# A change to a kernel

A Trainium2 kernel in raw Bass. Each change is traced through the code before it is run; then its result is given, and at the end why.

## The inputs

From the reference program:

~~~python
D_MODEL = 1024
BATCH = 1
SEQ = 1024
DEPTH = 1
DEC_BATCH = 8
DEC_SEQ = 4
PAST_LEN = 256
PAGE_SIZE = 128
SSM_WIDTH = D_MODEL // 2
SSM_GROUP_CH = 16
N_SSM_GROUPS = SSM_WIDTH // SSM_GROUP_CH
SSM_STATE = 64
HEAD_DIM = 64
HEADS_PER_GROUP = D_MODEL // 256
WINDOWS = (128, 512, 2048)
DILATIONS = (1, 4, 16)
N_ATTN_GROUPS = len(WINDOWS)
ATTN_QKV_WIDTH = N_ATTN_GROUPS * HEADS_PER_GROUP * HEAD_DIM
ATTN_OUT_WIDTH = HEADS_PER_GROUP * HEAD_DIM
IN_PROJ_WIDTH = SSM_WIDTH + 3 * ATTN_QKV_WIDTH
N_EXPERT_GROUPS = 4
EXPERTS_PER_GROUP = 8
N_EXPERTS = N_EXPERT_GROUPS * EXPERTS_PER_GROUP
TOP_K_IN_GROUP = 2
EXPERT_FF = D_MODEL // 4
RMS_EPS = 1e-6
NEG_INF = -1e30
kernel_name = "hybrid_s5_dilated_attn_hmoe_step"
~~~

The reference program's inputs, by name, type and shape:

~~~text
x_prompt: float32 [1, 1024, 1024]
x_sample: float32 [8, 4, 1024]
cache_k_w128: float32 [1, 8, 128, 4, 64]
cache_v_w128: float32 [1, 8, 128, 4, 64]
cache_k_w512: float32 [1, 8, 256, 4, 64]
cache_v_w512: float32 [1, 8, 256, 4, 64]
cache_k_w2048: float32 [1, 8, 256, 4, 64]
cache_v_w2048: float32 [1, 8, 256, 4, 64]
state_ssm_re: float32 [1, 8, 32, 64]
state_ssm_im: float32 [1, 8, 32, 64]
c_prompt: float32 [1, 1024]
c_sample: float32 [8, 1024]
w_ada: float32 [1, 1024, 6144]
b_ada: float32 [1, 6144]
g_norm_mix: float32 [1, 1024]
g_norm_ffn: float32 [1, 1024]
g_final: float32 [1024]
w_in: float32 [1, 1024, 2816]
ssm_a_re: float32 [1, 32, 64]
ssm_a_im: float32 [1, 32, 64]
ssm_b_re: float32 [1, 32, 64, 16]
ssm_b_im: float32 [1, 32, 64, 16]
ssm_c_re: float32 [1, 32, 16, 64]
ssm_c_im: float32 [1, 32, 16, 64]
ssm_log_step: float32 [1, 32]
ssm_d: float32 [1, 512]
w_glu: float32 [1, 512, 512]
w_br_ssm: float32 [1, 512, 1024]
w_br_attn: float32 [1, 256, 1024]
w_mgate: float32 [1, 1024, 2048]
b_mgate: float32 [1, 2048]
w_out: float32 [1, 1024, 1024]
w_router_grp: float32 [1, 1024, 4]
b_router_grp: float32 [1, 4]
w_router_exp: float32 [1, 1024, 32]
b_router_exp: float32 [1, 32]
w_exp_gate: float32 [1, 32, 1024, 256]
w_exp_up: float32 [1, 32, 1024, 256]
w_exp_down: float32 [1, 32, 256, 1024]
~~~

## The kernel

This version passes the check below. Parts that the changes do not touch are left out, as marked.

~~~python
import math
from contextlib import ExitStack
import numpy as np
import concourse.bass as bass
from concourse import mybir
ALU = mybir.AluOpType
ACT = mybir.ActivationFunctionType
AX = mybir.AxisListType
F32 = mybir.dt.float32
I32 = mybir.dt.int32
U32 = mybir.dt.uint32
P = 128
D = 1024
KT = D // P
# ... lines 15 to 18 left out
TT = SEQ // P
NT = TT + 1
# ... lines 21 to 23 left out
GROUPS = 3
# ... lines 25 to 31 left out
NE, NG, EPG, FF = 32, 4, 8, 256
CHUNK = 32
# ... lines 34 to 40 left out
TILES = [0, 8, 1, 2, 3, 4, 5, 6, 7]
PARTS = [(0, 5), (5, 7), (7, 9)]
GSLOTS, DSLOTS = 5, 4
EPS = 1e-6
NEG = -1e30
RING = 4
WB = 256
# ... lines 48 to 51 left out
        self.sem, self.n = sem, 0
    def step(self, eng, ins):
        self.n += 1
        ins.then_inc(self.sem, 1)
        eng.wait_ge(self.sem, self.n)
def build(nc, I, O, scratch):
    ctx = ExitStack()
    with ctx:
# ... lines 60 to 62 left out
        def sem(name):
            if front_sems is not None:
                s = nc.alloc_semaphore(name)
                front_sems.append(s)
                return s
            return ctx.enter_context(nc.semaphore(name))
        ident = sb("ident", [P, P])
# ... lines 70 to 77 left out
        v_mem = sb("v_new", [P, 3 * WB])
# ... lines 79 to 82 left out
        big = sb("big", [P, 19584])
# ... lines 84 to 87 left out
        psum = ctx.enter_context(nc.psum_tensor("psum", [P, 8, 512], F32))
        bank = [psum[:, i, :] for i in range(8)]
# ... lines 90 to 161 left out
        with ExitStack() as st:
# ... lines 163 to 212 left out
            with nc.Block() as block:
                @block.sync
                def _(sp):
# ... lines 216 to 219 left out
                    for n, blk in enumerate(order):
# ... lines 221 to 228 left out
                        if n < KT:
                            sp.dma_start(ring[:, n % RING, :], w_ada[n * P:(n + 1) * P, 0:2 * D]).then_inc(s_w[n % RING], 16)
# ... lines 231 to 240 left out
                def _(pool):
# ... lines 242 to 249 left out
                    pool.dma_start(vec, I["b_ada"][0:1, 2 * D:6 * D].to_broadcast([1 + DEC_B, 4 * D])).then_inc(s_vin, 16)
                    pool.dma_start(g_vec, I["g_norm_ffn"][0:1, :].to_broadcast([1 + DEC_B, D])).then_inc(s_vin, 16)
                    def store_vector(v):
                        pool.wait_ge(s_vready, v + 1)
                        cols = slice(v * D, (v + 1) * D)
                        pool.dma_start(scratch["vector_p"][:, cols], vec[0:1, cols]).then_inc(s_vout, 16)
# ... lines 256 to 274 left out
                def _(pe):
# ... lines 276 to 281 left out
                    nc.tensor.transpose(bank[0][:, 256:336], p_rows[:, :], ident[0:80, 0:80]).then_inc(s_ct, 1)
# ... lines 283 to 470 left out
                def _(act):
# ... lines 472 to 491 left out
                    for e, u in enumerate(units):
                        if u[0] != "x" and units[e - 1][0] == "x":
# ... lines 494 to 496 left out
                            for k in range(1, KT, 2):
                                nc.scalar.activation(ht3[:, k, 0:SEQ], ht3[:, k, 0:SEQ], ACT.Identity,
                                                     bias=mod_t[:, k, 0:1], scale=gain1[:, k, 0:1]).then_inc(s_hma, 1)
                            for g in range(len(QK)):
                                act.wait_ge(s_pr, nth[g, "P1"])
                                nc.scalar.activation(quarter(g, 1, 0), bank_of(g, 0), ACT.Copy).then_inc(s_pa, 1)
# ... lines 503 to 507 left out
                                nc.scalar.activation(quarter(g, 0, 0), bank_of(g, 0), ACT.Copy).then_inc(s_pa, 1)
                            act.wait_ge(s_adt, 2)
                            for i, dst in enumerate((q_new, k_new)):
                                nc.scalar.activation(dst[:, :, :], bank[0][:, 6 * NS * i:6 * NS * (i + 1)].rearrange("p (c n) -> p c n", c=6),
                                                     ACT.Copy).then_inc(s_modv, 1)
                        if e + 3 in v_unit:
# ... lines 514 to 516 left out
                            nc.scalar.activation(v_tile[i % 4], token_cols(*v_strided[i], ht3), ACT.Copy).then_inc(s_vt, 1)
                        if e == len(units) - 3:
                            act.wait_ge(s_unit, last_unit["v", 1])
                            for t in range(2):
                                nc.scalar.activation(u_tile[t], ht3[:, :, t:SEQ:L], ACT.Copy).then_inc(s_tile, 1)
# ... lines 522 to 524 left out
                        if u[0] == "x":
                            _, t, hf = u
                            r = rows_of(t)
                            nc.scalar.activation(ht3[:, 4 * hf:4 * hf + 4, t * P:t * P + r],
                                                 bank[e % NB].rearrange("p (k n) -> p k n", k=4)[:, :, 0:r], ACT.Copy).then_inc(s_ev["act"], 1)
# ... lines 530 to 532 left out
                def _(dve):
# ... lines 534 to 561 left out
                    def normalise(part, tiles):
                        dve.wait_ge(s_ssq, part + 1)
                        cols = slice(tiles[0], tiles[-1] + 1)
                        V.tensor_scalar(ssq[:, cols], ssq[:, cols], 1.0 / D, EPS, ALU.mult, ALU.add).then_inc(s_ms, 1)
# ... lines 566 to 655 left out
                    def modulate_samples():
# ... lines 657 to 659 left out
                        V.tensor_tensor(h_s, h_s, mod_t[:, 0:8, 1:9].unsqueeze(3).to_broadcast(per_seq), ALU.add).then_inc(s_hmd, 1)
# ... lines 661 to 752 left out
        with ExitStack() as st:
# ... lines 754 to 760 left out
            with nc.Block() as block:
                @block.gpsimd
                def _(pool):
# ... lines 764 to 766 left out
                    for a, r in cleared:
                        pool.dma_start(scratch["expert_rows"][a:a + r, :], zeros[0:r, :]).then_inc(s_vst, 16)
# ... lines 769 to 919 left out
                def _(act):
                    A = nc.scalar
                    def copy_tile(t):
                        if t >= 2:
                            act.wait_ge(s_uu, t - 1)
                        A.activation(u_tile[t % 2], ht3[:, :, t:SEQ:L], ACT.Copy).then_inc(s_tile, 1)
                    for i in range(NU + 2):
# ... lines 927 to 937 left out
                        if 1 <= i <= NU:
                            for x in range(kb_before[i - 1], kb_before[i]):
                                if x % 2 == 0:
# ... lines 941 to 943 left out
                                    A.activation(pt_sb[:, (i - 1) % 2, x - kb_before[i - 1], :, :],
                                                 bank[4].rearrange("p (s c) -> p s c", s=HEADS), ACT.Copy).then_inc(s_pta, 1)
                        if i >= 2:
                            u = i - 2
                            act.wait_ge(s_pv, u + 1)
                            A.activation(o_sb[:, u % OB, :, 0:HD], bank[6][:, 0:WB].rearrange("p (h d) -> p h d", h=HEADS),
                                         ACT.Copy).then_inc(s_o, 1)
                        if i % 2 == 0 and 2 <= i < 2 * (TT - 1):
                            copy_tile(i // 2 + 1)
                        if U_STEPS <= i < NU:
# ... lines 954 to 960 left out
                            act.dma_start(scratch["gates"][u // 3, :, u % 3 * CW:(u % 3 + 1) * CW], g_att[:, u % GB, :]).then_inc(s_gst[u % GB], 16)
# ... lines 962 to 965 left out
                def _(sp):
# ... lines 967 to 985 left out
                    sp.dma_start(scratch["u_new"], u_s[:, :]).then_inc(s_us, 16)
# ... lines 987 to 1025 left out
        s_kc, s_vc = [sem(f"cache_k{g}_loaded") for g in range(GROUPS)], [sem(f"cache_v{g}_loaded") for g in range(GROUPS)]
# ... lines 1027 to 1051 left out
        with ExitStack() as st:
# ... lines 1053 to 1079 left out
            with nc.Block() as block:
                @block.sync
                def _(sp):
# ... lines 1083 to 1098 left out
                    for g in range(GROUPS):
# ... lines 1100 to 1105 left out
                        if g:
                            sp.wait_ge(s_or, g)
                            for h in range(HEADS):
                                sp.dma_start(scratch["att_rows"][SEQ:N, g - 1, h, :], d_sb[h * NS:(h + 1) * NS, :]).then_inc(s_ost, 16)
                    sp.wait_ge(s_or, GROUPS)
                    for h in range(HEADS):
                        sp.dma_start(scratch["att_rows"][SEQ:N, GROUPS - 1, h, :], d_sb[h * NS:(h + 1) * NS, :]).then_inc(s_ost, 16)
                    sp.wait_ge(s_clr, 1)
                    for m_, (_, t0, t1) in zip(merge, MERGE):
                        t1 = min(t1, TT)
                        sp.dma_start(m_[:, 0:t1 - t0].rearrange("p t g h d -> p t (g h d)"),
                                     scratch["att_rows"][t0 * P:t1 * P].rearrange("(t p) g h d -> p t (g h d)", p=P)).then_inc(s_all, 16)
                    sp.wait_ge(s_ost, 64 * GROUPS)
                    sp.dma_start(merge[1][0:NS, TT - 5].rearrange("p g h d -> p (g h d)"),
                                 scratch["att_rows"][SEQ:N].rearrange("n g h d -> n (g h d)")).then_inc(s_all, 16)
# ... lines 1121 to 1123 left out
                def _(pool):
                    G = nc.gpsimd
# ... lines 1126 to 1128 left out
                    G.memset(pt_z[1], 0.0).then_inc(s_zero, 1)
# ... lines 1130 to 1141 left out
                    G.tensor_tensor(ca_im, tmp, ca_im, ALU.subtract).then_inc(s_ca, 1)
                @block.tensor
                def _(pe):
# ... lines 1145 to 1159 left out
                    T_.transpose(bank[3][:, 0:48], par_rows[:, :], ident[0:48, 0:48]).then_inc(s_pt4, 1)
# ... lines 1161 to 1170 left out
                    for g in range(GROUPS):
# ... lines 1172 to 1200 left out
                        nc.tensor.transpose(bank[1][0:NS, 256:256 + P], p2[:, DK[g]:DK[g] + NS], ident[:, :]).then_inc(s_ptp, 1)
                        fill(f"values{g}")
                        pe.wait_ge(s_pte, g + 1)
                        pe.wait_ge(s_vc[g], 16 * (KB[g] if g < 2 else 16))
# ... lines 1205 to 1228 left out
                def _(dve):
# ... lines 1230 to 1241 left out
                    V.tensor_copy(par_rows[32:48, :].rearrange("p (r s) -> p r s", r=2),
                                  ls[32:48, :].unsqueeze(2).to_broadcast([16, 2, SSM_S])).then_inc(s_dtr, 1)
# ... lines 1244 to 1406 left out
                def _(act):
                    A = nc.scalar
                    done = [ATT_UNITS]
                    def finish(step):
                        for u in range(done[0], done[0] + FILL[step]):
# ... lines 1412 to 1417 left out
                            act.dma_start(scratch["gates"][u // 3, :, u % 3 * CW:(u % 3 + 1) * CW], g_sb[:, u % GB, :]).then_inc(s_gst[u % GB], 16)
# ... lines 1419 to 1429 left out
                    A.activation(sm[:, 6, :], sm[:, 3, :], ACT.Exp, scale=float(L)).then_inc(s_a4, 1)
# ... lines 1431 to 1445 left out
                    A.activation(small[1][:, :, :, :], small[0][:, :, :, :], ACT.Exp, scale=-1.0).then_inc(s_ex, 1)
# ... lines 1447 to 1471 left out
        def load_gates(sp, u):
            for i in range(2):
                sp.dma_start(sg[:, u % GL, i, :], scratch["gates"][8 * i + u % 8, :, u // 8 * CW:(u // 8 + 1) * CW]).then_inc(s_gl5[u % GL], 16)
        s_lgt, s_lgc, s_lgst = (sem("late_gate_in_psum"), sem("late_gate_ready"), [sem(f"late_gate_stored{i}") for i in range(2)])
        with ExitStack() as st:
# ... lines 1477 to 1489 left out
            with nc.Block() as block:
# ... lines 1491 to 1529 left out
                def _(pool):
                    G = nc.gpsimd
                    G.memset(us.rearrange("p g j c -> p (g j c)"), 0.0).then_inc(s_usz, 1)
                    G.memset(toe.rearrange("p g c -> p (g c)"), 0.0).then_inc(s_tz, 1)
                @block.scalar
                def _(act):
                    A = nc.scalar
                    late_done = [0]
                    def late(n):
                        for i in range(late_done[0], late_done[0] + n):
# ... lines 1540 to 1543 left out
                            A.activation(g_late[:, i % 2, :], bank[LATE_BANK[i]][:, 0:CW], ACT.Identity, bias=prm_t[:, 64 + x:65 + x]).then_inc(s_lgc, 1)
                            act.wait_ge(s_lgc, i + 1)
                            act.dma_start(scratch["gates"][x, :, j * CW:(j + 1) * CW], g_late[:, i % 2, :]).then_inc(s_lgst[i % 2], 16)
                        late_done[0] += n
                    for i in range(8):
                        act.wait_ge(s_ut, i + 1)
                        A.activation(u_t[:, 4 * i:4 * i + 4, 0:NCH], bank[i % 2].rearrange("p (g c) -> p g c", g=4), ACT.Copy).then_inc(s_ue, 1)
                    for i in range(8):
# ... lines 1552 to 1556 left out
                        if i == 2:
                            act.wait_ge(s_ust, 1)
                            A.activation(u_t[:, :, NCH:NCH + 16], bank[0].rearrange("p (g c) -> p g c", c=16), ACT.Copy).then_inc(s_ue, 1)
                    act.wait_ge(s_deye, 1)
                    def copy_w(n):
# ... lines 1562 to 1564 left out
                        A.activation(w_sb[:, n % 2, :, :], bank[4 + n % 2][:, 0:2 * P].rearrange("p (i c) -> p i c", i=2), ACT.Copy).then_inc(s_we, 1)
                    copy_w(0)
                    for n in range(SP2):
# ... lines 1568 to 1573 left out
                        A.activation(vs[:, :, n, :], src[:, :, NCH:136], ACT.Copy).then_inc(s_ve, 1)
# ... lines 1575 to 1595 left out
                def _(pe):
                    T_ = nc.tensor
                    late_done = [0]
                    def late(n):
                        for i in range(late_done[0], late_done[0] + n):
# ... lines 1601 to 1603 left out
                            if same:
                                pe.wait_ge(s_lgc, same[-1] + 1)
# ... lines 1606 to 1676 left out
                    for q in range(4):
# ... lines 1678 to 1680 left out
                        if q == 1:
                            pe.wait_ge(s_lgc, 12 + SCAN_FILL)
# ... lines 1683 to 1744 left out
                def _(dve):
# ... lines 1746 to 1762 left out
                    V.tensor_tensor(d_eye, d_row.rearrange("p (g c) -> p g c", g=SSM_G),
                                    ident[0:SSM_C, 0:SSM_C].unsqueeze(1).to_broadcast([SSM_C, SSM_G, SSM_C]), ALU.mult).then_inc(s_deye, 1)
# ... lines 1765 to 1822 left out
        VEC = ("gate1", "gain2", "shift2", "gate2")
        VEC_COL = {"gate1": 0, "shift2": D, "gain2": 2 * D, "gate2": 3 * D}
        u_flat = u_rows[:, :, :, :].rearrange("p g j c -> p (g j c)")
        row_p = {v: u_flat[:, i * D:(i + 1) * D] for i, v in enumerate(VEC)}
        row_s = {v: big[0:NS, o:o + D] for v, o in zip(VEC, (3136, 4160, 5184, 2112))}
        merged_t = big[:, 10560:19008].rearrange("p (k n) -> p k n", k=KT)
        x2 = h_t[:, 0:TT * D].rearrange("p (t d) -> p t d", t=TT)
# ... lines 1830 to 1838 left out
        def merge_sync(sp):
            for u in range(GL, 8 * CH):
# ... lines 1841 to 1845 left out
                if 8 <= u < 16:
                    v, x0 = VEC[(u - 8) // 2], VEC_COL[VEC[(u - 8) // 2]]
                    if u % 2 == 0:
                        sp.dma_start(row_p[v], scratch["vector_p"][:, x0:x0 + D].to_broadcast([P, D])).then_inc(s_vec[0], 16)
                    else:
                        sp.dma_start(row_s[v], scratch["vector_s"][:, x0:x0 + D]).then_inc(s_vec[1], 16)
# ... lines 1852 to 1871 left out
        def merge_vector(dve):
            V = nc.vector
            c = Counted(s_dve5)
            for u in range(8 * CH):
                m_, j = u % 8, u // 8
                tok = slice(j * CW, (j + 1) * CW)
# ... lines 1878 to 1890 left out
        w_top = sb("w_top", [P, 2, NT])
        blk_i = sb("expert_of_block", [1, OVB + 1], I32)
        ids = [sb(f"ids{i}", [P, NT]) for i in range(2)]
        ss5 = sb("ss5", [P, NT])
        row_bias = sb("router_bias", [P, NG + NE])
        limits = sb("expert_limits", [P, 3, NE])
# ... lines 1897 to 1902 stand in the diff
        ov_block = sb("overflow_block", [P, PAIRS, 2, OVB])
        w_gu_sb = [sb(f"w_gate_up{i}", [P, KT * 2 * FF]) for i in range(2)]
        seq, tri, ones = band_mask[:, 0:P], band_mask[:, P:2 * P], pair_mask[:, :]
        w_r = dec_mask[1][:, :].rearrange("p (k e) -> p k e", k=KT)
        h2_row = [big[:, 7232 + i * D:8256 + i * D] for i in range(2)]
        h2_t = big[:, 9280:10304].rearrange("p (k n) -> p k n", k=KT)
# ... lines 1909 to 1914 left out
        x_t = [u_flat[:, i * D:(i + 1) * D] for i in range(2)]
        y_e = [u_flat[:, 2 * D:3 * D], big[:, 3136:4160]]
        sil, hid, hid_t = ([big[:, 11328 + 512 * a + 256 * i:11584 + 512 * a + 256 * i] for i in range(2)] for a in range(3))
        l_gu, l_dn = w_gu[(NE - 1) % GSLOTS], w_dn[(NE - 1) % DSLOTS]
# ... lines 1919 to 1922 left out
        at = [0]
        def take(*shape):
            n = int(np.prod(shape))
            v = R[:, at[0]:at[0] + n]
            at[0] += n
# ... lines 1928 to 1933 left out
        logits = take(NT, NG + NE)
# ... lines 1935 to 1939 left out
        both, earlier = take(NT, NE), take(NT, NE)
# ... lines 1941 to 1966 left out
        s_rt, s_rb, s_xs5 = sem("router_w_loaded"), sem("router_b_loaded"), sem("x_sample_rows_again")
        s_op5, s_x2, s_sq5, s_m5, s_rt5, s_h2 = (sem("out_in_psum"), sem("x2_ready"), sem("x2_squares"), sem("x2_mean_square"),
                                                 sem("x2_root"), sem("h2_ready"))
        s_ht5, s_hc5, s_lg, s_lgc = (sem("h2_t_in_psum"), sem("h2_t_copied"), sem("logits_in_psum"), sem("logits_ready"))
        s_h2s = [sem(f"h2_rows_stored{i}") for i in range(2)]
# ... lines 1972 to 2015 left out
        loop_gate, loop_at = w_gu_sb[0][:, 0:D], w_gu_sb[0][:, D:D + NT * P].rearrange("p (t n) -> p t n", t=NT)
# ... lines 2017 to 2021 left out
        sq8 = ring_all[:, 0:D]
# ... lines 2023 to 2025 left out
        g_row = row_p["gate1"]
        def halves(x):
            return x.rearrange("p (f c) -> p f c", f=2)
        with nc.Block() as block:
            @block.sync
            def _(sp):
                merge_sync(sp)
                sp.wait_ge(s_mu, 8 * CH)
                sp.wait_ge(s_md, 8 * CH)
                for t in range(TT):
                    sp.dma_start(x2[:, t, :], I["x_prompt"][0, t * P:(t + 1) * P, :]).then_inc(s_xr5[min(t, 1)], 16)
                sp.dma_start(w_r[:, :, 0:NG], I["w_router_grp"][0].rearrange("(k p) e -> p k e", p=P)).then_inc(s_rt, 16)
                sp.dma_start(w_r[:, :, NG:NG + NE], I["w_router_exp"][0].rearrange("(k p) e -> p k e", p=P)).then_inc(s_rt, 16)
# ... lines 2039 to 2044 stand in the diff
                load_down(sp, 1)
                sp.wait_ge(s_op5, NT)
                load_gate_up(sp, 1)
                load_gate_up(sp, 2)
                sp.wait_ge(s_h2s[0], 16 * 5)
                sp.wait_ge(s_h2s[1], 16 * 4)
                sp.wait_ge(s_ht5, NT + 1)
                load_down(sp, 2)
                load_gate_up(sp, 3)
                sp.wait_ge(s_lg, NT)
# ... lines 2055 to 2059 left out
                for e in range(4, NE - 1):
                    if e + 1 < NE - 1:
# ... lines 2062 to 2065 left out
                sp.wait_ge(s_gup, LAST[NE - 1 - GSLOTS] + 1)
                sp.wait_ge(s_dn, LAST[NE - 1 - DSLOTS] + 1)
                turns = loop_turns(sp)
                with sp.Fori(0, turns) as n:
                    e = sp.value_load(blk_i[0:1, bass.ds(n, 1)], min_val=0, max_val=NE - 1)
                    for a, name in enumerate(("w_exp_gate", "w_exp_up")):
# ... lines 2072 to 2076 left out
                    for t in ADD_ORDER:
                        for rows, s_rows, row0 in ((gr, s_fa, 0), (gs, s_fb, TOKENS)):
                            sp.dma_start(rows[t][0:rows_of(t), :], scratch["expert_rows"][row0 + t * P:row0 + t * P + rows_of(t), :]).then_inc(s_rows[t], 16)
                    sp.wait_ge(s_ldn, n + 1)
                    for a, t in enumerate(ADD_ORDER):
# ... lines 2082 to 2087 left out
            def _(pool):
                G = nc.gpsimd
                c = Counted(s_pool6)
                G.iota(small_i, pattern=[[1, P]], base=0, channel_multiplier=0).then_inc(s_io6, 1)
                G.iota(ids_i[:, 0:1], pattern=[[0, 1]], base=TILES[0] * P, channel_multiplier=1).then_inc(s_io6, 1)
                G.iota(ids_i[:, 1:2], pattern=[[0, 1]], base=TILES[1] * P, channel_multiplier=1).then_inc(s_io6, 1)
                G.iota(ids_i[:, 2:NT], pattern=[[P, NT - 2]], base=TILES[2] * P, channel_multiplier=1).then_inc(s_io6, 1)
                c.step(pool, G.memset(tri, 1.0))
                c.step(pool, G.memset(ones, 1.0))
                G.affine_select(out=tri, in_=tri, compare_op=ALU.is_gt, fill=0.0, base=0,
                                pattern=[[1, P]], channel_multiplier=-1).then_inc(s_tri, 1)
                pool.wait_ge(s_op5, NT)
# ... lines 2100 to 2105 stand in the diff
                                         bounds_check=N - 1, oob_is_err=False).then_inc(s_xg[b % 2], 16)
                pool.wait_ge(s_h2s[0], 16 * 5)
                pool.wait_ge(s_h2s[1], 16 * 4)
                pool.wait_ge(s_map, 1)
                def scatter(b):
                    pool.wait_ge(s_dna, b + 1)
                    pool.wait_ge(s_dnd, b + 1)
                    G.indirect_dma_start(scratch["expert_rows"], bass.IndirectOffsetOnAxis(ap=row_i[:, b:b + 1], axis=0), y_e[b % 2], None,
# ... lines 2114 to 2125 left out
                def loop_block(n, column):
# ... lines 2127 to 2132 left out
                    nc.gpsimd.indirect_dma_start(lx, None, scratch["h2_rows"],
# ... lines 2134 to 2137 left out
                loop_block(0, slice(0, 1))
# ... lines 2139 to 2143 left out
            def _(pe):
# ... lines 2145 to 2147 left out
                    pe.wait_ge(s_w5[n], 16)
                pe.wait_ge(s_md, 8)
                def out_block(i, b):
                    t = TILES[i]
                    r = rows_of(t)
                    if b == 0 and i >= 2:
# ... lines 2154 to 2159 stand in the diff
                        m.then_inc(s_half5, 1)
                    if b == 3:
                        m.then_inc(s_op5, 1)
                def out_samples(i):
                    for k in range(KT):
                        for b in range(4):
# ... lines 2166 to 2168 left out
                    m.then_inc(s_op5, 1)
                def turn_h2(i):
                    r = rows_of(TILES[i])
                    pe.wait_ge(s_h2, i + 1)
                    if i >= 1:
                        pe.wait_ge(s_hc5, i)
                    for k in range(KT):
                        m = T_.transpose(bank[4 + k // 4][:, (k % 4) * P:(k % 4) * P + r], h2_row[i % 2][0:r, k * P:(k + 1) * P], ident[0:r, 0:r])
                    m.then_inc(s_ht5, 1)
                def route(i):
                    r = rows_of(TILES[i])
                    pe.wait_ge(s_hc5, i + 1)
                    if i == 0:
                        pe.wait_ge(s_rt, 32)
                    if i >= 1:
                        pe.wait_ge(s_lgc, i)
# ... lines 2185 to 2203 stand in the diff
                    for what in range(2):
                        pe.wait_ge(s_sel, 3 + what)
                        if what:
                            pe.wait_ge(s_map, 1)
                        for x in range(2 * (b - a)):
                            m = T_.matmul(FOUND[:, what * ROUNDS:(what + 1) * ROUNDS], at_place[:, x, :], in_block[:, x, what, :],
                                          start=(x == 0), stop=(x == 2 * (b - a) - 1))
                        m.then_inc(s_tp, 1)
                def rank(g):
                    a, b = PARTS[g]
                    pe.wait_ge(s_cnt, g + 1)
                    if g == 0:
                        pe.wait_ge(s_tri, 1)
                    f = "p t e -> p (t e)"
                    T_.matmul(RANK[g], tri, both[:, a:b, :].rearrange(f), start=True, stop=False)
                    T_.matmul(RANK[g], ones, earlier[:, a:b, :].rearrange(f), start=False, stop=True).then_inc(s_rank, 1)
# ... lines 2220 to 2226 left out
                for i in range(NT):
# ... lines 2228 to 2234 left out
                    out_block(i, 1)
                    if i == 2:
                        route(0)
                        out_block(i, 2)
                    if i >= 2:
                        turn_h2(i - 1)
# ... lines 2241 to 2254 stand in the diff
                find_last()
                def turn_x(b):
                    i = b % 2
                    pe.wait_ge(s_xg[i], 16 * (b // 2 + 1))
                    if b >= 1:
                        pe.wait_ge(s_txc, b)
                    for k in range(KT):
                        m = T_.transpose(bank[2 + k // 4][:, (k % 4) * P:(k % 4 + 1) * P], xg[i][:, k:D:KT], ident[:, :])
# ... lines 2263 to 2269 left out
                def gate_up(b):
# ... lines 2271 to 2275 left out
                    for k in range(KT):
                        for c, e in enumerate(experts_of(b)):
                            at = slice(CHUNK * c, CHUNK * (c + 1))
                            m = T_.matmul(bank[i][at, :], x_t[i][:, k * P + CHUNK * c:k * P + CHUNK * (c + 1)],
# ... lines 2280 to 2288 left out
                def down(b):
# ... lines 2290 to 2294 left out
                    for f in range(2):
                        for k in range(2):
                            for c, e in enumerate(experts_of(b)):
                                at = slice(CHUNK * c, CHUNK * (c + 1))
# ... lines 2299 to 2371 left out
            def _(act):
# ... lines 2373 to 2378 left out
                    A.activation(eg[:, 0:n, :], eg[:, 0:n, :], ACT.Exp).then_inc(s_ex, 1)
                    A.activation(e2[:, 0:n], e2[:, 0:n], ACT.Exp).then_inc(s_ex, 1)
                def copy_h2(i):
                    r = rows_of(TILES[i])
                    act.wait_ge(s_ht5, i + 1)
                    if i >= 1:
# ... lines 2385 to 2390 stand in the diff
                    t = TILES[i]
                    r = rows_of(t)
                    act.wait_ge(s_x2, i + 1)
                    if i < NT - 1:
# ... lines 2395 to 2416 stand in the diff
                    if b >= 2:
                        act.wait_ge(s_gup, b - 1)
                    A.activation(x_t[b % 2].rearrange("p (a c) -> p a c", a=2), psum[:, 2:4, :], ACT.Copy).then_inc(s_txc, 1)
                def copy_loop_x(n):
                    act.wait_ge(s_ltx, n + 1)
                    A.activation(lx_t.rearrange("p (a c) -> p a c", a=2), psum[:, 2:4, :], ACT.Copy).then_inc(s_ltxc, 1)
# ... lines 2423 to 2436 left out
                act.dma_start(g_row, I["g_final"].rearrange("(o d) -> o d", o=1).to_broadcast([P, D])).then_inc(s_gf, 16)
                act.wait_ge(s_hid, ROUNDS)
                with act.Fori(0, turns) as n:
# ... lines 2440 to 2443 left out
                    for a, t in enumerate(ADD_ORDER):
# ... lines 2445 to 2448 left out
                        A.activation(sq8[0:r, :], x2_of(t)[0:r, :], ACT.Square, scale=1.0 / math.sqrt(D), accum_out=ss8[0:r, t:t + 1]).then_inc(s_sq8, 1)
# ... lines 2450 to 2453 left out
            def _(dve):
# ... lines 2455 to 2478 left out
                def tile(i):
# ... lines 2480 to 2482 left out
                    dve.wait_ge(s_op5, i + 1)
# ... lines 2484 to 2491 left out
                    h2 = h2_row[i % 2][0:r, :]
                    if i >= 2:
                        dve.wait_ge(s_h2s[i % 2], 16 * (i // 2))
                        dve.wait_ge(s_ht5, i - 1)
                    if t == TT:
                        for b in range(4):
                            m = V.tensor_copy(h2[:, b * WB:(b + 1) * WB], bank[2 * (i % 2)][32 * b:32 * b + 32, 0:WB])
                        c.step(dve, m)
                        c.step(dve, V.tensor_tensor(h2, h2, rows_["gate1"][0:r, :], ALU.mult))
                    else:
                        c.step(dve, V.tensor_tensor(h2.rearrange("p (b c) -> p b c", b=2),
                                                    psum[0:r, 2 * (i % 2):2 * (i % 2) + 2, :],
                                                    rows_["gate1"][0:r, :].rearrange("p (b c) -> p b c", b=2), ALU.mult))
                    V.tensor_tensor(x2_of(t)[0:r, :], x2_of(t)[0:r, :], h2, ALU.add).then_inc(s_x2, 1)
                    dve.wait_ge(s_sq5, i + 1)
                    V.tensor_scalar(ss5[0:r, t:t + 1], ss5[0:r, t:t + 1], 1.0 / D, EPS, ALU.mult, ALU.add).then_inc(s_m5, 1)
                    dve.wait_ge(s_rt5, i + 1)
                    c.step(dve, V.reciprocal(ss5[0:r, t:t + 1], ss5[0:r, t:t + 1]))
# ... lines 2510 to 2539 stand in the diff
                    if i == 0:
                        dve.wait_ge(s_rb, 32)
                    V.tensor_tensor(logits[0:r, i, :], bank[6][0:r, 0:NG + NE], row_bias[0:r, :], ALU.add).then_inc(s_lgc, 1)
                def choose(g):
                    a, b = PARTS[g]
                    n = b - a
                    dve.wait_ge(s_lgc, b)
# ... lines 2547 to 2549 left out
                    def wide(v, w):
                        return v[:, 0:n].unsqueeze(2).to_broadcast([P, n, w])
                    def first_of(out, values, best, eq, w):
                        tt(eq[:, 0:n], values, wide(best, w), ALU.is_equal)
                        c.step(dve, V.scalar_tensor_tensor(out=eq[:, 0:n], in0=eq[:, 0:n], scalar=-64.0,
                                                           in1=seq[:, 0:w].unsqueeze(1).to_broadcast([P, n, w]), op0=ALU.mult, op1=ALU.add))
                        red(vmin[:, 0:n], eq[:, 0:n], ALU.min)
                        tt(out[:, 0:n], eq[:, 0:n], wide(vmin, w), ALU.is_equal)
                    lg, le = logits[:, a:b, 0:NG], logits[:, a:b, NG:NG + NE]
                    by_group = [P, n, NG, EPG]
                    red(gmax[:, 0:n], lg, ALU.max)
                    first_of(ohg, lg, gmax, eq4, NG)
                    tt(prod[:, 0:n], le.rearrange("p t (g k) -> p t g k", g=NG), ohg[:, 0:n].unsqueeze(3).to_broadcast(by_group), ALU.mult)
# ... lines 2563 to 2586 left out
                def weigh(g):
                    a, b = PARTS[g]
                    n = b - a
                    dve.wait_ge(s_ex, 2 * (g + 1))
                    red(gsum[:, 0:n], eg[:, 0:n], ALU.add)
                    c.step(dve, V.scalar_tensor_tensor(out=w1[:, 0:n], in0=e2[:, 0:n], scalar=1.0, in1=gsum[:, 0:n], op0=ALU.add, op1=ALU.mult))
                    c.step(dve, V.reciprocal(w_top[:, 0, a:b], w1[:, 0:n]))
                    tt(w_top[:, 1, a:b], w_top[:, 0, a:b], e2[:, 0:n], ALU.mult)
                def select(g):
                    a, b = PARTS[g]
                    n = b - a
                    dve.wait_ge(s_rank, g + 1)
                    ranks = RANK[g].rearrange("p (t e) -> p t e", e=NE)
                    by_expert = [P, n, NE]
                    tt(full[:, 0:n], ranks, cap.unsqueeze(1).to_broadcast(by_expert), ALU.is_ge)
                    tt(pos[:, 0:n], ranks, first.unsqueeze(1).to_broadcast(by_expert), ALU.add)
                    c.step(dve, V.scalar_tensor_tensor(out=pos[:, 0:n], in0=full[:, 0:n], scalar=float(NO_SLOT), in1=pos[:, 0:n], op0=ALU.mult, op1=ALU.add))
                    for k in range(2):
                        tt(picked[:, k, 0:n], mem[:, k, a:b, :], pos[:, 0:n], ALU.mult)
                        red(slot_f[:, k, a:b], picked[:, k, 0:n], ALU.add)
                    if TT in TILES[a:b]:
                        x = TILES.index(TT)
                        c.step(dve, V.memset(slot_f[NS:2 * NS, :, x], float(NO_SLOT)))
                        c.step(dve, V.memset(slot_f[2 * NS:P, :, x], float(NO_SLOT)))
                    c.step(dve, V.tensor_copy(slot_i[:, :, a:b], slot_f[:, :, a:b]))
                    ints = place_i[:, :, 0:2 * n].rearrange("p a (k t) -> p a k t", k=2)
                    c.step(dve, V.tensor_scalar(ints[:, 0], slot_i[:, :, a:b], 7, None, ALU.logical_shift_right))
                    c.step(dve, V.tensor_scalar(ints[:, 1], slot_i[:, :, a:b], P - 1, None, ALU.bitwise_and))
                    c.step(dve, V.tensor_copy(place[:, :, 0:2 * n], place_i[:, :, 0:2 * n]))
                    sh = [P, 2 * n, P]
                    tt(at_place[:, 0:2 * n], seq.unsqueeze(1).to_broadcast(sh), place[:, 1, 0:2 * n].unsqueeze(2).to_broadcast(sh), ALU.is_equal)
                    sh = [P, 2 * n, ROUNDS]
                    tt(in_block[:, 0:2 * n, 1], seq[:, 0:ROUNDS].unsqueeze(1).to_broadcast(sh), place[:, 0, 0:2 * n].unsqueeze(2).to_broadcast(sh), ALU.is_equal)
                    for k in range(2):
                        half = in_block[:, k * n:(k + 1) * n]
                        tt(half[:, :, 0], half[:, :, 1], ids[k][:, a:b].unsqueeze(2).to_broadcast([P, n, ROUNDS]), ALU.mult)
                        if g < 2:
                            tt(half[:, :, 1], half[:, :, 1], w_top[:, k, a:b].unsqueeze(2).to_broadcast([P, n, ROUNDS]), ALU.mult)
                    dve.sem_inc(s_sel, 1)
                def weights_of_last():
                    a, b = PARTS[2]
                    n = b - a
                    for k in range(2):
                        half = in_block[:, k * n:(k + 1) * n, 1]
                        tt(half, half, w_top[:, k, a:b].unsqueeze(2).to_broadcast([P, n, ROUNDS]), ALU.mult)
                    dve.sem_inc(s_sel, 1)
                for i in range(NT):
# ... lines 2634 to 2642 stand in the diff
                        weigh(0)
# ... lines 2644 to 2652 stand in the diff
                weights_of_last()
                dve.wait_ge(s_tp, 3)
                c.step(dve, V.scalar_tensor_tensor(out=row_i[:, :], in0=FOUND[:, 0:ROUNDS], scalar=float(NO_TOKEN), in1=found0[:, 0:ROUNDS],
                                                   op0=ALU.add, op1=ALU.add))
                V.tensor_scalar(tok_i[:, :], row_i[:, :], TOKENS - 1, None, ALU.bitwise_and).then_inc(s_map, 1)
                dve.wait_ge(s_tp, 4)
                V.tensor_tensor(w_slot[:, :], FOUND[:, ROUNDS:2 * ROUNDS], found0[:, ROUNDS:2 * ROUNDS], ALU.add).then_inc(s_map, 1)
                dve.wait_ge(s_map, 2)
                slot_gate = v_mem[:, 0:512]
                of_prompt, of_sample = v_mem[:, 512:512 + ROUNDS], v_mem[:, 640:640 + ROUNDS]
# ... lines 2663 to 2666 left out
                def overflow_blocks():
# ... lines 2668 to 2673 left out
                    c.step(dve, V.tensor_scalar(blocks[:, NE - 1:NE], blocks[:, NE - 1:NE], 1.0, None, ALU.max))
                    c.step(dve, V.tensor_tensor_scan(incl, ones[:, 0:NE], blocks, 0.0, ALU.mult, ALU.add))
                    for q in range(0, OVB, 8):
                        n = min(8, OVB - q)
                        part = cmp_[:, 0:n * NE].rearrange("p (b e) -> p b e", e=NE)
# ... lines 2679 to 2734 left out
                def copy_down(b):
# ... lines 2736 to 2738 left out
                    for f, s in enumerate((s_dna, s_dnd)):
                        at = slice(512 * f, 512 * (f + 1))
                        c.step(dve, V.tensor_scalar(slot_gate, row_p["gate2"][:, at], of_prompt[:, b:b + 1], of_sample[:, b:b + 1], ALU.mult, ALU.add))
                        V.tensor_tensor(y_e[b % 2][:, at], down_bank(b, f), slot_gate, ALU.mult).then_inc(s, 1)
# ... lines 2743 to 2762 left out
                V.tensor_copy(ident_first[:, :], ident[:, :]).then_inc(s_lfl, 1)
                dve.wait_ge(s_lfl, 2)
                turns = loop_turns(dve)
                with dve.Fori(0, turns) as n:
# ... lines 2767 to 2773 left out
                    V.tensor_scalar(loop_gate, row_p["gate2"], loop_is[:, 0:1], loop_is[:, 1:2], ALU.mult, ALU.add).then_inc(s_lprep, 1)
# ... lines 2775 to 2790 left out
                    def add_loop(a):
# ... lines 2792 to 2795 left out
                        if t == TT:
                            V.tensor_tensor(halves(loop_gate[0:r, :]), rows, halves(row_s["gate2"][0:r, :]), ALU.mult).then_inc(s_lad, 1)
# ... lines 2798 to 2803 left out
                    for a in range(NT + 1):
# ... lines 2805 to 2808 left out
                        if a >= 1:
# ... lines 2810 to 2812 left out
                            V.reciprocal(ss8[0:v, u:u + 1], ss8[0:v, u:u + 1]).then_inc(s_rc8, 1)
# ... lines 2814 to 2834 left out
def kernel(**inputs):
# ... lines 2836 to 2839 left out
    arrays, ins, outs, scratch = {}, {}, {}, {}
    for name, value in inputs.items():
        a = _np.ascontiguousarray(value)
        arrays["in_" + name] = a
        ins[name] = nc.dram_tensor("in_" + name, a.shape, mybir.dt.from_np(a.dtype), kind="ExternalInput").ap()
    for name, shape in _OUT:
        outs[name] = nc.dram_tensor("out_" + name, shape, F32, kind="ExternalOutput").ap()
    for name, shape in _SCRATCH:
        scratch[name] = nc.dram_tensor("tmp_" + name, shape, F32).ap()
# ... lines 2849 to 2851 left out
~~~

## The check

Each version is built for the chip and then run in the instruction-level simulator with its race detector on. The run must end, and the outputs must be finite and agree with the reference within bounds. A version can fail by a data race, a semaphore race, a deadlock, NaN or inf, wrong values, a read of memory that it has not written, or a refusal by the build. The simulator fills memory that was never written with NaN and refuses most reads of bytes that still belong to an earlier tile. The race detector takes semaphore waits and drains, with what follows from them, as order. Queue order serves between TensorE's matmuls and transposes, except in the row-tile case below; on another engine it does not order a compute instruction's write after an earlier compute instruction's read, whatever the distance. It also counts as data races, when nothing orders them, two engines on one PSUM bank and 32-partition quadrant, reads included; two matmuls from different row tiles of one tiling mode into one bank and quadrant; and two Pool instructions in which different Q7 cores both read or both write the same 16 partitions, the cores being counted from each operand's start partition. A wait on an engine's compute instruction covers its earlier compute instructions. Most reads of SBUF or PSUM bytes last written under another tensor's name are refused, padding included.

## Change 1, to the kernel above

~~~diff
--- before.py
+++ after.py
@@ -1897,6 +1897,14 @@
         cap, first, over = (limits[:, i, :] for i in range(3))
         idx = sb("idx", [P, 1], I32)
         lw, loop_tok = sb("loop_weight", [P, 1]), sb("loop_token", [P, 1])
+        w_rs = v_mem[:, 0:KT * (NG + NE)].rearrange("p (k e) -> p k e", k=KT)
+        vec_cols = v_mem[:, 320:320 + 2 * KT].rearrange("p (i k) -> p i k", i=2)
+        shift_logits = v_mem[:, 384:384 + NG + NE]
+        x2_last_t = big[:, 11328:12352].rearrange("p (k n) -> p k n", k=KT)
+        SHIFT_LOGITS, LAST_LOGITS = bank[6][:, 128:128 + NG + NE], bank[6][:, 192:192 + NG + NE]
+        s_vc, s_wrs, s_slg, s_slc = (sem("vector_columns_loaded"), sem("router_scaled"), sem("shift_logits_in_psum"),
+                                     sem("shift_logits_ready"))
+        s_rc5, s_lhg, s_lhr, s_lh2 = (sem("last_root_inverted"), sem("last_h2_gained"), sem("last_h2_normed"), sem("last_h2_ready"))
         ss_half, s_half5 = sb("ss_of_first_half", [P, 1]), sem("first_half_of_last_tile_in_psum")
         PAIRS = 6
         ov_place = sb("overflow_place", [P, PAIRS, P])
@@ -2039,6 +2047,9 @@
                 sp.dma_start(x2_s, I["x_sample"].rearrange("b t d -> (b t) d")).then_inc(s_xs5, 16)
                 sp.dma_start(row_bias[:, 0:NG], I["b_router_grp"].to_broadcast([P, NG])).then_inc(s_rb, 16)
                 sp.dma_start(row_bias[:, NG:NG + NE], I["b_router_exp"].to_broadcast([P, NE])).then_inc(s_rb, 16)
+                for i, v in enumerate(("gain2", "shift2")):
+                    sp.dma_start(vec_cols[:, i, :], scratch["vector_p"][:, VEC_COL[v]:VEC_COL[v] + D].rearrange("o (k p) -> p (o k)", p=P),
+                                 allow_slow_non_contiguous=True).then_inc(s_vc, 16)
                 load_gate_up(sp, 0)
                 load_down(sp, 0)
                 sp.wait_ge(s_h2, 2)
@@ -2100,6 +2111,11 @@
                 c.step(pool, G.memset(big[:, 16960:19008], 0.0))
                 c.step(pool, G.memset(tok_ov[:, OVB:OVB + 1], NO_TOKEN))
                 c.step(pool, G.memset(w_ov[:, OVB:OVB + 1], 0.0))
+                last_h2, last_x2 = h2_row[(NT - 1) % 2], x2[:, TILES[NT - 1], :]
+                pool.wait_ge(s_sq5, NT + 1)
+                G.tensor_tensor(last_h2, last_x2, row_p["gain2"], ALU.mult).then_inc(s_lhg, 1)
+                pool.wait_ge(s_lhr, 1)
+                G.tensor_tensor(last_h2, last_h2, row_p["shift2"], ALU.add).then_inc(s_lh2, 1)
                 def gather(b):
                     G.indirect_dma_start(xg[b % 2], None, scratch["h2_rows"],
                                          bass.IndirectOffsetOnAxis(ap=tok_i[:, b:b + 1], axis=0),
@@ -2154,6 +2170,8 @@
                         pe.wait_ge(s_x2, i - 1)
                     w = ring[:, b, :].rearrange("p (k c) -> p k c", k=KT)
                     for k in range(KT):
+                        if i == NT - 1 and b == 2 and k == KT // 2:
+                            rank(1)
                         m = T_.matmul(bank[2 * (i % 2) + b // 2][0:r, (b % 2) * WB:(b % 2 + 1) * WB],
                                       merged_t[:, k, t * P:t * P + r], w[:, k, :], start=(k == 0), stop=(k == KT - 1))
                     if b == 1 and i == NT - 1:
@@ -2185,19 +2203,23 @@
                     for k in range(KT):
                         m = T_.matmul(bank[6][0:r, 0:NG + NE], h2_t[:, k, 0:r], w_r[:, k, :], start=(k == 0), stop=(k == KT - 1))
                     m.then_inc(s_lg, 1)
-                def turn_last():
+                def shift_logits_product():
+                    pe.wait_ge(s_vc, 32)
+                    for k in range(KT):
+                        m = T_.matmul(SHIFT_LOGITS, vec_cols[:, 1, k:k + 1].to_broadcast([P, P]), w_r[:, k, :], start=(k == 0), stop=(k == KT - 1))
+                    m.then_inc(s_slg, 1)
+                def turn_last(f):
                     pe.wait_ge(s_hc5, NT - 1)
-                    for f in range(2):
-                        pe.wait_ge(s_h2, NT + f)
-                        for k in range(4 * f, 4 * f + 4):
-                            m = T_.transpose(bank[4 + f][:, (k % 4) * P:(k % 4 + 1) * P], h2_row[(NT - 1) % 2][:, k * P:(k + 1) * P], ident[:, :])
-                        m.then_inc(s_ht5, 1)
+                    pe.wait_ge(s_x2, NT + f)
+                    for k in range(4 * f, 4 * f + 4):
+                        m = T_.transpose(bank[4 + f][:, (k % 4) * P:(k % 4 + 1) * P], x2[:, TILES[NT - 1], k * P:(k + 1) * P], ident[:, :])
+                    m.then_inc(s_ht5, 1)
                 def route_last():
-                    pe.wait_ge(s_lgc, NT - 1)
+                    pe.wait_ge(s_wrs, 1)
                     for k in range(KT):
                         if k % 4 == 0:
                             pe.wait_ge(s_hc5, NT + k // 4)
-                        m = T_.matmul(bank[6][:, 0:NG + NE], h2_t[:, k, :], w_r[:, k, :], start=(k == 0), stop=(k == KT - 1))
+                        m = T_.matmul(LAST_LOGITS, x2_last_t[:, k, :], w_rs[:, k, :], start=(k == 0), stop=(k == KT - 1))
                     m.then_inc(s_lg, 1)
                 def find_last():
                     a, b = PARTS[2]
@@ -2241,14 +2263,17 @@
                     if i != 2:
                         out_block(i, 2)
                     out_block(i, 3)
+                    if i == NT - 1:
+                        turn_last(0)
                     if i >= 2:
                         route(i - 1)
+                    if i == 3:
+                        shift_logits_product()
                     if i == 6:
                         rank(0)
                     if i == 7:
                         find(0)
-                rank(1)
-                turn_last()
+                turn_last(1)
                 route_last()
                 find(1)
                 rank(2)
@@ -2385,6 +2410,9 @@
                         act.wait_ge(s_lg, i)
                     A.activation(h2_t.rearrange("p (b k) n -> p b k n", b=2)[:, :, :, 0:r],
                                  psum[:, 4:6, :].rearrange("p b (k n) -> p b k n", k=4)[:, :, :, 0:r], ACT.Copy).then_inc(s_hc5, 1)
+                def copy_last(f):
+                    act.wait_ge(s_ht5, NT + f)
+                    A.activation(x2_last_t[:, 4 * f:4 * f + 4, :], bank[4 + f].rearrange("p (k n) -> p k n", k=4), ACT.Copy).then_inc(s_hc5, 1)
                 for i in range(NT):
                     if i >= 1:
                         copy_h2(i - 1)
@@ -2395,22 +2423,24 @@
                         A.activation(h2_row[i % 2][0:r, :], x2_of(t)[0:r, :], ACT.Square, accum_out=ss5[0:r, t:t + 1]).then_inc(s_sq5, 1)
                     else:
                         A.activation(h2_row[i % 2][:, 0:512], x2[:, t, 0:512], ACT.Square, accum_out=ss_half[:, 0:1]).then_inc(s_sq5, 1)
+                        copy_last(0)
                         act.wait_ge(s_x2, NT + 1)
                         A.activation(h2_row[i % 2][:, 512:D], x2[:, t, 512:D], ACT.Square, accum_out=ss5[:, t:t + 1]).then_inc(s_sq5, 1)
                     act.wait_ge(s_m5, i + 1)
                     A.activation(ss5[0:r, t:t + 1], ss5[0:r, t:t + 1], ACT.Sqrt).then_inc(s_rt5, 1)
                     if i == NT - 1:
+                        copy_last(1)
                         A.activation(spare[:, 0:1], spare[:, 1:2], ACT.Exp)
-                    act.wait_ge(s_h2, i + 1 if i < NT - 1 else NT + 1)
+                        act.wait_ge(s_lhg, 1)
+                        act.wait_ge(s_rc5, 1)
+                        A.activation(h2_row[i % 2], h2_row[i % 2], ACT.Copy, scale=ss5[:, t:t + 1]).then_inc(s_lhr, 1)
+                        act.wait_ge(s_lh2, 1)
+                    else:
+                        act.wait_ge(s_h2, i + 1)
                     act.dma_start(scratch["h2_rows"][t * P:t * P + r, :], h2_row[i % 2][0:r, :]).then_inc(s_h2s[i % 2], 16)
                     if i in (5, 7):
                         exponentials((i - 5) // 2)
                         A.activation(spare[:, 0:1], spare[:, 1:2], ACT.Sqrt)
-                for f in range(2):
-                    act.wait_ge(s_ht5, NT + f)
-                    if f == 0:
-                        act.wait_ge(s_lg, NT - 1)
-                    A.activation(h2_t[:, 4 * f:4 * f + 4, :], bank[4 + f].rearrange("p (k n) -> p k n", k=4), ACT.Copy).then_inc(s_hc5, 1)
                 exponentials(2)
                 def copy_x(b):
                     act.wait_ge(s_tx, b + 1)
@@ -2510,30 +2540,41 @@
                     c.step(dve, V.scalar_tensor_tensor(out=h2, in0=x2_of(t)[0:r, :], scalar=ss5[0:r, t:t + 1], in1=rows_["gain2"][0:r, :],
                                                        op0=ALU.mult, op1=ALU.mult))
                     V.tensor_tensor(h2, h2, rows_["shift2"][0:r, :], ALU.add).then_inc(s_h2, 1)
-                def last_tile():
-                    i = NT - 1
-                    t = TILES[i]
+                last_halves = [slice(512 * f, 512 * (f + 1)) for f in range(2)]
+                def last_half(f):
+                    i, t, at = NT - 1, TILES[NT - 1], last_halves[f]
                     h2 = h2_row[i % 2]
-                    halves = [slice(512 * f, 512 * (f + 1)) for f in range(2)]
-                    dve.wait_ge(s_h2s[i % 2], 16 * (i // 2))
-                    dve.wait_ge(s_ht5, i - 1)
-                    dve.wait_ge(s_half5, 1)
-                    for f, at in enumerate(halves):
-                        if f:
-                            dve.wait_ge(s_op5, NT)
-                        c.step(dve, V.tensor_tensor(h2[:, at], bank[2 * (i % 2) + f], row_p["gate1"][:, at], ALU.mult))
-                        V.tensor_tensor(x2[:, t, at], x2[:, t, at], h2[:, at], ALU.add).then_inc(s_x2, 1)
-                        dve.wait_ge(s_sq5, NT + f)
-                        if f == 0:
-                            c.step(dve, V.tensor_scalar(ss_half[:, 0:1], ss_half[:, 0:1], 1.0 / D, EPS, ALU.mult, ALU.add))
+                    if f == 0:
+                        dve.wait_ge(s_h2s[i % 2], 16 * (i // 2))
+                        dve.wait_ge(s_ht5, i - 1)
+                        dve.wait_ge(s_half5, 1)
+                    else:
+                        dve.wait_ge(s_op5, NT)
+                    c.step(dve, V.tensor_tensor(h2[:, at], bank[2 * (i % 2) + f], row_p["gate1"][:, at], ALU.mult))
+                    V.tensor_tensor(x2[:, t, at], x2[:, t, at], h2[:, at], ALU.add).then_inc(s_x2, 1)
+                def last_root():
+                    t = TILES[NT - 1]
+                    dve.wait_ge(s_sq5, NT)
+                    c.step(dve, V.tensor_scalar(ss_half[:, 0:1], ss_half[:, 0:1], 1.0 / D, EPS, ALU.mult, ALU.add))
+                    dve.wait_ge(s_sq5, NT + 1)
                     V.scalar_tensor_tensor(out=ss5[:, t:t + 1], in0=ss5[:, t:t + 1], scalar=1.0 / D, in1=ss_half[:, 0:1],
                                            op0=ALU.mult, op1=ALU.add).then_inc(s_m5, 1)
                     dve.wait_ge(s_rt5, NT)
-                    c.step(dve, V.reciprocal(ss5[:, t:t + 1], ss5[:, t:t + 1]))
-                    for at in halves:
-                        c.step(dve, V.scalar_tensor_tensor(out=h2[:, at], in0=x2[:, t, at], scalar=ss5[:, t:t + 1], in1=row_p["gain2"][:, at],
-                                                           op0=ALU.mult, op1=ALU.mult))
-                        V.tensor_tensor(h2[:, at], h2[:, at], row_p["shift2"][:, at], ALU.add).then_inc(s_h2, 1)
+                    V.reciprocal(ss5[:, t:t + 1], ss5[:, t:t + 1]).then_inc(s_rc5, 1)
+                def scale_router():
+                    dve.wait_ge(s_rt, 32)
+                    dve.wait_ge(s_vc, 32)
+                    V.tensor_tensor(w_rs[:, :, :], w_r, vec_cols[:, 0, :].unsqueeze(2).to_broadcast([P, KT, NG + NE]), ALU.mult).then_inc(s_wrs, 1)
+                def take_shift_logits():
+                    dve.wait_ge(s_slg, 1)
+                    V.tensor_tensor(shift_logits[:, :], SHIFT_LOGITS, row_bias[:, :], ALU.add).then_inc(s_slc, 1)
+                def take_last_logits():
+                    t = TILES[NT - 1]
+                    dve.wait_ge(s_lg, NT)
+                    dve.wait_ge(s_rc5, 1)
+                    dve.wait_ge(s_slc, 1)
+                    V.scalar_tensor_tensor(out=logits[:, NT - 1, :], in0=LAST_LOGITS, scalar=ss5[:, t:t + 1], in1=shift_logits[:, :],
+                                           op0=ALU.mult, op1=ALU.add).then_inc(s_lgc, 1)
                 def take_logits(i):
                     r = rows_of(TILES[i])
                     dve.wait_ge(s_lg, i + 1)
@@ -2634,9 +2675,16 @@
                     if i < NT - 1:
                         tile(i)
                     else:
-                        last_tile()
+                        last_half(0)
+                        weigh(1)
+                        select(1)
+                        last_half(1)
                     if i >= 1:
                         take_logits(i - 1)
+                    if i == 3:
+                        scale_router()
+                    if i == 4:
+                        take_shift_logits()
                     if i == 5:
                         choose(0)
                     if i == 6:
@@ -2644,9 +2692,8 @@
                         select(0)
                     if i == 7:
                         choose(1)
-                weigh(1)
-                select(1)
-                take_logits(NT - 1)
+                last_root()
+                take_last_logits()
                 choose(2)
                 select(2)
                 weigh(2)
~~~

### Trace

1. The diff, hunk by hunk.
 - Names: views of `v_mem` (`w_rs` 0:288, `vec_cols` 320:336, `shift_logits` 384:420), `x2_last_t` in `big` 11328:12352, `SHIFT_LOGITS` and `LAST_LOGITS` in bank 6 at columns 128:164 and 192:228, and eight semaphores.
 - sync: two DMAs from `vector_p` into `vec_cols`, on `s_vc`.
 - pool: two tensor_tensor on `last_h2`, on `s_lhg` and `s_lh2`.
 - PE: `rank(1)` moves inside `out_block(8, 2)`.
 - PE: `shift_logits_product` is new; `turn_last(f)` reads `x2` into bank 4+f; `route_last` writes `LAST_LOGITS` and drops its `s_lgc` wait.
 - PE loop: `turn_last(0)` precedes `route(7)`, and the shift product follows `route(2)`.
 - act: `copy_last`, a scaled Copy, and changed waits before the store.
 - dve: the last tile is split; `scale_router`, `take_shift_logits` and `take_last_logits` are new.
 - dve loop: `weigh(1)` and `select(1)` move between the two halves.

2. Names and first writers. `s_vc` was earlier a list, `s_vc[g]`, used in a block that has ended before the new assignment, so the new use sees a single semaphore. `vec_cols` is written by DMA; 2 × 16 = 32 matches `s_vc >= 32`. `w_rs` is written by `scale_router` after `s_rt >= 32` and `s_vc >= 32`, and read by PE after `s_wrs >= 1`. `w_rs` ends at 8 × 36 = 288, below 320; `vec_cols` ends at 336, below 384. `shift_logits` ends at 420. `slot_gate` takes columns 0:512 later on the same engine, after `s_map >= 2`, which depends on the last logits. No overlap among the new views.

3. Is there a cycle around the last tile? Suppose i = 8. PE runs `out_block(8, 1)`, which raises `s_half5`, and in block 2 `rank(1)` waits `s_cnt >= 2`. That count comes from `choose(1)`, run by DVE at the end of i = 7, needing `s_lgc >= 7`: `take_logits(0..6)`, whose last is fed by `route(6)` at PE i = 7. Then DVE runs `last_half(0)`: `s_h2s[0] >= 64` is met by the stores of tiles 0, 2, 4, 6, and `s_ht5 >= 7` by `turn_h2(0..6)`. This yields `s_x2 = 9`. `select(1)` needs `s_rank >= 2`, raised inside block 2. `turn_last(0)` needs `s_hc5 >= 8` (`copy_h2(7)`, the first act step at i = 8) and `s_x2 >= 9`. `last_half(1)` needs `s_op5 >= 9`, from `out_block(8, 3)`, which precedes `turn_last(0)`. Every wait has an earlier supplier, so no cycle shows.

4. Counts after that. `s_x2` reaches 10, `s_ht5` 10 and `s_sq5` 10, which is the pool's `NT + 1`. `s_hc5` is 8 from `copy_h2`, then 9 and 10 from `copy_last`. `s_lgc` reaches 9 with `take_last_logits`. The pool's gain product waits `s_sq5 >= 10`, after act's square wrote all of `h2_row[0]` and after DVE's `last_half(1)` reads, since the square follows `s_x2 >= 10`. The scaled Copy waits `s_lhg` and `s_rc5`, and the shift add waits `s_lhr`. That chain is closed.

5. `rank(1)` in the middle of an open accumulation: the columns of `RANK` are left out. `out_block(8, 2)` accumulates in bank 1. Whether `RANK[1]` shares that bank cannot be read here, and nothing printed says it does.

6. Bank 6 next. The bank is now used by `route` at columns 0:36, the shift product at 128:164 and the last product at 192:228, among others. The check counts two engines on one bank and quadrant, disjoint columns included; the Trainium skill's PSUM page says likewise that a different address in the same bank and quadrant still collides. So each PE write there needs order against each DVE read there.

7. Shift product against `take_logits(2)`. At PE i = 3 the code is `route(i - 1)`, i.e. `route(2)`, ending `m.then_inc(s_lg, 1)` with `s_lg = 3`, and then `shift_logits_product()`, whose only wait is `pe.wait_ge(s_vc, 32)`. At DVE i = 3, `take_logits(2)` does `dve.wait_ge(s_lg, 3)` and reads `bank[6][0:r, 0:NG + NE]`. Is there a wait that holds PE until that read is done? The order that serves is `pe.wait_ge(s_lgc, i)` in `route`, and `route(2)` waits `s_lgc >= 2`, which covers `take_logits(1)` only. `s_vc` comes from the sync queue's DMA, and nothing on the printed path to it waits for DVE's third logits. So eight matmuls into bank 6, all four quadrants, stand unordered beside a VectorE read of bank 6 on 128 partitions (tile `TILES[2] = 1`). PE starts them directly behind the event that releases the read. Nothing closes this one.

8. The reverse side, `take_shift_logits` against `route(4)`. DVE at i = 4 does `take_logits(3)`, which makes `s_lgc = 4`, then waits `s_slg` and reads `SHIFT_LOGITS`. PE at i = 5 runs `route(4)` with `pe.wait_ge(s_lgc, 4)`, covering `take_logits(3)` but not the read behind it. `turn_h2(4)` waits `s_h2 >= 5`, from `tile(4)`, which precedes the read. `s_slc` is waited on only by DVE. This pair is also unordered.

9. `route_last` against `take_logits(7)`. The removed `pe.wait_ge(s_lgc, NT - 1)` ordered them. Now k = 0 needs `s_wrs >= 1`, `s_hc5 >= 9` and, through `turn_last(1)`, `s_x2 >= 10`. The tenth `s_x2` comes from `last_half(1)`, which DVE issues before `take_logits(7)`. Only k = 4 waits `s_hc5 >= 10`, and act reaches `copy_last(1)` after `s_m5`, which follows `take_logits(7)`. The first four matmuls are therefore unordered against that read too.

10. Operands and values. `vec_cols[:, 1, k:k+1].to_broadcast([P, P])` as stationary puts shift · w on every row; gain is folded into `w_rs`, and the inverse root multiplies afterwards, so the algebra equals the old logits. Pool touches SBUF only, and each two-input op has at most one PSUM input (`row_bias` and `shift_logits` are SBUF).

11. Weighing. Build and values look sound, and no deadlock was found. The fault met first is step 7: a PE write and a DVE read on bank 6 with no order, present whatever the timing because no semaphore path joins them; steps 8 and 9 repeat it. The forecast is a PSUM bank race reported by the detector at the shift product.

Verdict before the run: it fails with a data race (chance of passing: 4 in 100).

### Result

The version failed with a data race.

~~~text
PsumBankConflict: PSUM bank conflict (core 0): DVE READ(psum) and the earlier PE WRITE(psum) both use PSUM bank 6, partitions 0-31, and nothing orders them: the earlier instruction is PE instruction #3071 and engine DVE is only synchronized with PE instructions through #3063.
Prior Instruction I-7419 :  PE Matmult out=[dt.float32@psum_set+3200:[[4096, 128], [1, 36]]] in=[dt.float32@dec_mask1_set+252:[[288, 128], [1, 36]], dt.float32@v_new_set+335:[[768, 128], [0, 128]]] start_tensor_calc=False stop_tensor_calc=True tile_size=(128, 128) tile_position=(0, 0)  update:S[shift_logits_in_psum]++1
Current Instruction I-10170 : DVE TensorTensor wait:S[logits_in_psum]>=3 out=[dt.float32@w_gate_up1_set+72:[[4096, 128], [1, 36]]] in=[dt.float32@psum_set+3072:[[4096, 128], [1, 36]], dt.float32@router_bias_set:[[36, 128], [1, 36]]] op=AluOpType.add  update:S[logits_ready]++1
~~~

## Trying a fix

Step 7 found this. The message pairs PE #3071, the shift product at PSUM 3200, with I-10170, `take_logits(2)` at 3072; DVE is synchronized through #3063, eight matmuls earlier. PE needs `s_lgc` 3 first. Steps 8 and 9 name the same slip, mended through `s_slc` and `s_lgc`.

~~~diff
--- before.py
+++ after.py
@@ -2201,4 +2201,6 @@
                     if i >= 1:
                         pe.wait_ge(s_lgc, i)
+                    if i == 4:
+                        pe.wait_ge(s_slc, 1)
                     for k in range(KT):
                         m = T_.matmul(bank[6][0:r, 0:NG + NE], h2_t[:, k, 0:r], w_r[:, k, :], start=(k == 0), stop=(k == KT - 1))
@@ -2206,4 +2208,5 @@
                 def shift_logits_product():
                     pe.wait_ge(s_vc, 32)
+                    pe.wait_ge(s_lgc, 3)
                     for k in range(KT):
                         m = T_.matmul(SHIFT_LOGITS, vec_cols[:, 1, k:k + 1].to_broadcast([P, P]), w_r[:, k, :], start=(k == 0), stop=(k == KT - 1))
@@ -2217,4 +2220,5 @@
                 def route_last():
                     pe.wait_ge(s_wrs, 1)
+                    pe.wait_ge(s_lgc, NT - 1)
                     for k in range(KT):
                         if k % 4 == 0:
~~~

Each bank 6 write now follows the preceding DVE read. No cycle appears: `take_logits(2)` needs only PE work through `route(2)`, `take_shift_logits` needs the product issued at i = 3, and `take_logits(7)` needs `route(7)`, ahead of `route_last`. No count changes. The remaining risk is a hidden second fault, chiefly the left-out bank of `RANK[1]`, the scaled Copy, or reused bytes in `big` and `v_mem`. Passing looks likely. Chance of passing: 85 in 100.

The patched version passed the check.

The run confirms that the three waits close the reported race and bring no deadlock; the patched version was not run on a chip. The patch cures the fault and keeps the change, except that it puts back the `s_lgc` wait that `route_last` had dropped. It gives up the overlap of the shift product with `take_logits(2)`. The `s_slc` hunk and the `route_last` hunk were not tested alone.

## Why change 1 failed

The rule that decides is that two engines on one bank and quadrant need an order, reads included. It comes from the check's text and from the Trainium skill's PSUM page, which measures a TensorE write beside a VectorE read, disjoint columns too, as `PSUM_COLLISION`. A chip would raise that error where the two overlap in time. Before the change, the `s_lgc` waits in `route` and `route_last` protected the reads by `take_logits`.

The trace in hindsight. The forecast was right. Step 7 decided it. Step 11 places the report at the shift product; it came at the DVE read, with the product as the prior instruction. One phrase in step 7 is false: "covers `take_logits(1)` only"; `s_lgc >= 2` covers `take_logits(0)` and `take_logits(1)`, which leaves the finding intact. Steps 8 and 9 name further unordered pairs on bank 6, likely, as no message names them; in the patched version `route(4)` waits `s_slc` and `route_last` waits `s_lgc` at NT − 1 = 8. Step 5 left the `RANK` columns open; the patched version keeps that placement, so the check accepts it. The trace never tested `x2_last_t` (11328:12352) lying inside `merged_t` (10560:19008). `turn_last(0)` stands behind the last `out_block` on PE, so `s_ht5` covers those reads.

To carry over. When a change adds a matmul into other columns of a PSUM bank already in use, check its order against every other engine's read or write of that bank in the same 32-partition quadrants, both before and after it, because disjoint columns do not separate them.
